# A change to a kernel

A Trainium2 kernel in raw Bass. Each change is traced through the code before it is run; then its result is given, and at the end why.

## The inputs

From the reference program:

~~~python
D_MODEL = 1024
BATCH = 1
SEQ = 2048
DEPTH = 2
CHUNK = 64
D_MIX = D_MODEL
N_GROUPS = 4
GROUP_W = D_MIX // N_GROUPS
HEAD_DIM = 64
N_HEADS_G = GROUP_W // HEAD_DIM
FOX_BLOCK = 128
SWA_WINDOW = 128
SWA_CHUNKS = SWA_WINDOW // CHUNK
SWA_KV_HEADS = 2
KV_W = SWA_KV_HEADS * HEAD_DIM
RWKV_LORA = 64
RWKV_PRE = 3 * GROUP_W + 2 * RWKV_LORA
CONV_WIDTH = 3
ROPE_THETA = 10000.0
EPS = 1e-6
RWKV_LN_EPS = 64e-5
IN_COLS = (GROUP_W, GROUP_W, GROUP_W, N_HEADS_G, GROUP_W,
           RWKV_PRE, GROUP_W,
           GROUP_W, KV_W, KV_W, GROUP_W,
           GROUP_W, GROUP_W, GROUP_W, GROUP_W)
D_IN = 3 * GROUP_W + N_HEADS_G + GROUP_W + RWKV_PRE + GROUP_W + GROUP_W + 2 * KV_W + GROUP_W + 4 * GROUP_W
kernel_name = "hybrid_fox_rwkv7_swa_shortconv_trunk"
_drawn_inputs = setup_inputs
def setup_inputs(seed: int = 0) -> dict:
    key = jax.random.key(seed)
    ks = jax.random.split(key, 24)
    f32 = jnp.float32
    L = DEPTH
    def nrm(k, shape, scale):
        return jax.random.normal(k, shape, f32) * scale
    return {
        "x": nrm(ks[0], (BATCH, SEQ, D_MODEL), 1.0),
        "norm_g": 1.0 + nrm(ks[1], (L, D_MODEL), 0.02),
        "w_in": nrm(ks[2], (L, D_MODEL, D_IN), D_MODEL ** -0.5),
        "fox_b_f": 2.0 + nrm(ks[3], (L, N_HEADS_G), 0.5),
        "fox_q_norm": 1.0 + nrm(ks[4], (L, HEAD_DIM), 0.02),
        "fox_k_norm": 1.0 + nrm(ks[5], (L, HEAD_DIM), 0.02),
        "rwkv_mu": jax.random.uniform(ks[6], (L, RWKV_PRE), f32),
        "rwkv_w0": -3.0 + nrm(ks[7], (L, GROUP_W), 0.5),
        "rwkv_w_up": nrm(ks[8], (L, RWKV_LORA, GROUP_W), 0.1 * RWKV_LORA ** -0.5),
        "rwkv_a0": nrm(ks[9], (L, GROUP_W), 0.1),
        "rwkv_a_up": nrm(ks[10], (L, RWKV_LORA, GROUP_W), 0.5 * RWKV_LORA ** -0.5),
        "rwkv_k_k": 0.85 + nrm(ks[11], (L, GROUP_W), 0.05),
        "rwkv_k_a": 1.0 + nrm(ks[12], (L, GROUP_W), 0.05),
        "rwkv_r_k": nrm(ks[13], (L, N_HEADS_G, HEAD_DIM), 0.1),
        "rwkv_ln_g": 1.0 + nrm(ks[14], (L, GROUP_W), 0.02),
        "rwkv_ln_b": nrm(ks[15], (L, GROUP_W), 0.02),
        "swa_sinks": nrm(ks[16], (L, N_HEADS_G), 0.5),
        "swa_q_norm": 1.0 + nrm(ks[17], (L, HEAD_DIM), 0.02),
        "swa_k_norm": 1.0 + nrm(ks[18], (L, HEAD_DIM), 0.02),
        "conv_w": nrm(ks[19], (L, CONV_WIDTH, GROUP_W), CONV_WIDTH ** -0.5),
        "w_out": nrm(ks[20], (L, D_MIX, D_MODEL), D_MIX ** -0.5),
    }
def setup_inputs(seed=0):
    import zlib
    import numpy as np
    out = dict(_drawn_inputs(seed))
    spreads = {}
    factors = {'fox_q_norm': 8.0,
     'fox_k_norm': 8.0,
     'rwkv_w_up': 8.0,
     'rwkv_a0': 3.029,
     'rwkv_k_k': 4.39,
     'rwkv_ln_g': 7.222,
     'rwkv_ln_b': 6.724,
     'swa_sinks': 8.0,
     'swa_q_norm': 8.0,
     'swa_k_norm': 8.0}
    for name, (base, spread) in spreads.items():
        noise = np.random.default_rng([zlib.crc32(name.encode()), seed]).standard_normal(out[name].shape)
        drawn = base * np.exp(spread * noise) if base else spread * noise
        out[name] = __import__('jax').numpy.asarray(drawn.astype(out[name].dtype))
    for name, factor in factors.items():
        out[name] = (out[name] * factor).astype(out[name].dtype)
    return out
~~~

## The kernel

This version passes the check below. Parts that the changes do not touch are left out, as marked.

~~~python
import concourse.bass as bass
from concourse import mybir
from contextlib import ExitStack
import numpy as np
F32 = mybir.dt.float32
F32R = mybir.dt.float32r
BF16 = mybir.dt.bfloat16
ALU = mybir.AluOpType
ACT = mybir.ActivationFunctionType
AX = mybir.AxisListType
L, T, DM = 2, 2048, 1024
GW, HD, NH = 256, 64, 4
DIN = 3972
KC = DM // 128
TB = 512
NB = T // TB
NT = T // 128
PAD = 64
CH = 64
R_FQ, R_FK, R_FV, R_FF, R_FG = 0, 256, 512, 768, 772
R_PRE, R_RG, R_SQ, R_SK, R_SV, R_SG = 1028, 1924, 2180, 2436, 2564, 2692
R_CB, R_CC, R_CX, R_CG = 2948, 3204, 3460, 3716
C_NG, C_MU, C_W0, C_A0, C_KK, C_KA, C_RK, C_LG, C_LB = 0, 8, 15, 17, 19, 21, 23, 25, 27
C_GN, C_CW, C_SINK, C_BF, NPAR = 29, 36, 42, 46, 47
# ... lines 25 to 27 left out
EPS, LN_EPS = 1e-6, 64e-5
CDEC = -0.5 * float(np.exp(-0.5))
class Phase:
    def __init__(self, nc, ctx, name):
        self.nc, self.ctx, self.name = nc, ctx, name
        self.sems = []
        ctx.callback(self.close)
    def close(self):
        self.nc.clear_and_free_semaphores(self.sems)
        self.nc.all_engine_barrier(sem_only=True)
    def sb(self, n, shape, dt=F32):
        return self.ctx.enter_context(self.nc.sbuf_tensor(f"{self.name}_{n}", shape, dt))
    def ps(self, n, shape, dt=F32):
        return self.ctx.enter_context(self.nc.psum_tensor(f"{self.name}_{n}", shape, dt))
    def sem(self, n):
        self.sems.append(self.nc.alloc_semaphore(f"{self.name}_{n}"))
        return self.sems[-1]
# ... lines 45 to 121 stand in the diff
        self.raw = P.sb("raw", [128, KC, 128])
        self.w_hi = [P.sb(f"w_hi{q}", [128, KC, 128], F32R) for q in range(2)]
        self.w_lo = [P.sb(f"w_lo{q}", [128, KC, 128], F32R) for q in range(2)]
        self.stage = [P.sb(f"stage{q}", [128, TB]) for q in range(2)]
        self.acc = [P.ps(f"acc{q}", [128, TB]) for q in range(2)]
        self.raw_in, self.raw_free, self.whi_rdy = P.sem("raw_in"), P.sem("raw_free"), P.sem("whi_rdy")
        self.w_rdy, self.w_free, self.acc_rdy, self.acc_free, self.stage_rdy, self.stage_st = (
            [P.sem(f"{n}{q}") for q in range(2)] for n in ("w_rdy", "w_free", "acc_rdy", "acc_free", "stage_rdy", "stage_st"))
    def act_start(self, act, first=0):
        act.sem_inc(self.raw_free, 1)
        act.sem_inc(self.w_free[first], 1)
        for q in range(2):
            act.sem_inc(self.acc_free[q], 1)
            act.sem_inc(self.stage_st[q], 16)
    def act_load(self, act, r, m=128):
        act.wait_ge(self.raw_free, 1)
        act.sem_inc(self.raw_free, -1)
        act.dma_start(self.raw[:, :, 0:m], self.wl[:, bass.ds(r, m)].rearrange("(k p) c -> p k c", p=128)).then_inc(self.raw_in, 16)
    def act_split(self, act, q, m=128):
        act.wait_ge(self.raw_in, 16)
        act.sem_inc(self.raw_in, -16)
        act.wait_ge(self.w_free[q], 1)
        act.sem_inc(self.w_free[q], -1)
        self.nc.scalar.activation(self.w_hi[q][:, :, 0:m], self.raw[:, :, 0:m], ACT.Copy).then_inc(self.whi_rdy, 1)
    def pool_weights(self, pool, q, m=128):
        pool.wait_ge(self.whi_rdy, 1)
# ... lines 148 to 247 stand in the diff
                    J.act_load(act, follows)
# ... lines 249 to 288 stand in the diff
            tiles(pe, body)
# ... lines 290 to 314 stand in the diff
            tiles(v, body)
PREP_FILL = (("th", 16), ("lora", 24), ("ssk", 20), ("bs", 36))
SCAN_FILL = (("tok", 7), ("p2", 5), ("s3", 5), ("s4", 4), ("s5", 5), ("s6", 5), ("s7", 6), ("s8", 5), ("s9", 6), ("wz", 6), ("g", 8), ("c0", 10), ("c1", 10), ("y", 14))
assert sum(n for _, n in PREP_FILL) == sum(n for _, n in SCAN_FILL) == 3 * KC * NB
def units_done(plan, stage):
    unit, before = 3 * KC, 0
    for name, n in plan:
        if name == stage:
            return range(before // unit, (before + n) // unit)
# ... lines 324 to 330 stand in the diff
        assert NU == (R_FF + GW) // 128 and NU % 2 == 0
        pars, half = P.sb("pars", [128, NPAR]), P.sb("half", [128, NPAR])
# ... lines 333 to 342 left out
        s = {n: P.sem(n) for n in names}
        p_in, pre_free = ([P.sem(f"{n}{q}") for q in two] for n in ("p_in", "pre_free"))
        J = Projector(P, nc, l, w_in, h_hi, h_lo, projT)
        block = ctx.enter_context(nc.Block())
# ... lines 347 to 355 left out
        def _(sp):
# ... lines 357 to 360 left out
            def load(i, q):
                sp.wait_ge(pre_free[q], 1)
                sp.sem_inc(pre_free[q], -1)
                sp.dma_start(pre[q][:], projT[R_PRE:R_PRE + 896, bass.ds(i * PB + (PAD - 1), PB + 1)].rearrange("(k p) t -> p k t", p=128)).then_inc(p_in[q], 16)
            def put(i, n, buf, sem):
                sp.dma_start(rw[n * GW:(n + 1) * GW, bass.ds(i * PB, PB)].rearrange("(k p) t -> p k t", p=128), buf).then_inc(sem, 16)
            def body(i, q, row, follows):
                if follows is not None:
                    load(i + 1, 1 - q)
                sp.wait_ge(s["v_rdy"], 1)
                sp.sem_inc(s["v_rdy"], -1)
                put(i, 4, xs[:, 4:6, :], s["v_st"])
                J.sp_store(sp, row, 0)
                J.sp_store(sp, row, 1)
                sp.wait_ge(s["out_rdy"], 1)
                sp.sem_inc(s["out_rdy"], -1)
                for n, buf in ((0, ta), (1, tr), (2, tb), (3, tk_), (5, bv)):
                    put(i, n, buf[:], s["out_st"])
                J.sp_store(sp, row, 2)
                J.sp_store(sp, row, 3)
# ... lines 381 to 454 left out
        def _(act):
            A = nc.scalar.activation
            C = nc.scalar.copy
# ... lines 458 to 495 left out
        def _(pool):
            units(pool, lambda i, q, row, follows: J.pool_weights(pool, q))
        @block.tensor
        def _(pe):
            M = nc.tensor.matmul
            pe.wait_ge(s["c_in"], 64)
            def body(i, q, row, follows):
# ... lines 503 to 523 left out
                for p in two:
                    ins = M(pb[:, p, :], bones[:], rk[:, p, :], start=True, stop=True)
                ins.then_inc(s["bs_rdy"], 1)
                fill("bs")
# ... lines 528 to 534 stand in the diff
        md, mb_, mk_, eye = P.sb("md", [128, 3, 64]), P.sb("mb", [128, 2, 64]), P.sb("mk", [128, 2, 64]), P.sb("eye", [128, 64])
        cr = [P.sb(f"cr{e}", [128, NH, 4, 64]) for e in two]
        bt, kt = ([P.sb(f"{n}{e}", [128, NH, 64]) for e in two] for n in ("bt", "kt"))
        nat = [P.sb(f"nat{e}", [128, 4, 2, 128]) for e in two]
        pe_all = P.sb("pend", [128, NH, T // CH])
        aq = P.sb("aq", [128, NH, 2, 64])
# ... lines 541 to 543 left out
        p2, p4, p8, x1, xn, yy = (P.sb(n, [128, NH, 64]) for n in ("p2", "p4", "p8", "x1", "xn", "yy"))
# ... lines 545 to 549 left out
        J = Projector(P, nc, l, w_in, h_hi, h_lo, projT)
# ... lines 551 to 554 left out
        sems = ("c_in", "n_rdy", "mb", "mk", "tok", "d_rdy", "p2_m", "p2t_m", "p2_a", "p2_d", "ak_rdy", "tok_ev", "s3a", "s3d", "p4_a", "x2_d", "s4a", "s4d", "p8_a", "x3_d",
                "q_m", "q_a", "s5", "x4", "s6a", "s6d", "x4_a", "y_d", "s7", "x5", "s8a", "s8d", "x5_a", "y2_d", "s9", "x6", "wz_m", "wz_d", "g_m", "g_d", "s_m", "s_d", "s2_m", "s2_d", "y_m", "yt_a", "yt_m", "y_a", "y_ev", "y_st", "i_ok")
        s = {n: P.sem(n) for n in sems}
        i_in, in_free = [P.sem(f"i_in{e}") for e in two], [P.sem(f"in_free{e}") for e in two]
        block = ctx.enter_context(nc.Block())
        def take(eng, sem, n=1):
# ... lines 561 to 567 left out
        def _(sp):
# ... lines 569 to 574 left out
            def load(t, e):
                take(sp, in_free[e], 2)
                for n, buf, slot in ((0, cr[e], (0, 3)), (1, cr[e], (1, 2)), (2, bt[e], None), (3, kt[e], None)):
                    for c in two:
                        src = rw[n * GW:(n + 1) * GW, bass.ds(t * 128 + 64 * c, 64)].rearrange("(h c) t -> c h t", c=64)
                        sp.dma_start(buf[half[c]] if slot is None else buf[half[c], :, slot[c], :], src).then_inc(i_in[e], 16)
                for j, n in enumerate((0, 2, 3, 4)):
                    sp.dma_start(nat[e][:, j], rw[n * GW:(n + 1) * GW, bass.ds(t * 128, 128)].rearrange("(k p) t -> p k t", p=128)).then_inc(i_in[e], 16)
            def store(t, row, e):
                for b in range(NB):
                    if b == NB - 1:
                        take(sp, s["y_a"])
                        sp.dma_start(mixT[GW:2 * GW, bass.ds(t * 128, 128)].rearrange("(k p) t -> p k t", p=128), yst[:]).then_inc(s["y_st"], 16)
                    J.sp_store(sp, row, b)
# ... lines 589 to 600 left out
        def _(pool):
            tiles(pool, lambda t, row, e: J.pool_weights(pool, e))
# ... lines 603 to 743 left out
        def _(act):
# ... lines 745 to 748 left out
            C = nc.scalar.copy
# ... lines 750 to 798 left out
            J.act_load(act, R_RG)
            J.act_split(act, 0)
            with act.Fori(0, NT // 2 - 1) as i:
                for e in two:
                    body(i * 2 + e, i * 256 + (R_RG + (1 + e) * 128), e)
            body(NT - 2, DIN - 128, 0)
# ... lines 805 to 811 stand in the diff
        stores = [j for j, turn in steps if turn or not tiles[j][1]]
        pars, gsc = P.sb("pars", [128, NPAR]), P.sb("gsc", [128, NX])
        gather, spread = P.sb("gather", [128, NX, NR]), P.sb("spread", [NR, NX, 128])
        perm = P.sb("perm", [128, 128])
        cs = P.sb("cs", [128, 2, T])
        x = [P.sb(f"x{j}", [128, T]) for j in range(NX)]
        sq = [P.sb(f"sq{q}", [128, T]) for q in range(2)]
        rs, sw = P.sb("rs", [NR, T]), P.sb("sw", [128, T])
# ... lines 820 to 822 left out
        s = {n: P.sem(n) for n in names}
        x_in = [P.sem(f"x_in{j}") for j in range(NX)]
        sq_rdy, sq_free = ([P.sem(f"{n}{q}") for q in range(2)] for n in ("sq_rdy", "sq_free"))
        block = ctx.enter_context(nc.Block())
# ... lines 827 to 841 left out
                sp.sem_inc(s["o_rdy"], -1)
                sp.dma_start(projT[tiles[j][0]:tiles[j][0] + 128, PAD:PAD + T], x[j][:]).then_inc(s["st"], 16)
# ... lines 844 to 846 left out
        def _(act):
            A = nc.scalar.activation
# ... lines 849 to 856 left out
                    act.sem_inc(s["z_rdy"], -1)
# ... lines 858 to 882 left out
            pe.sem_inc(s["r_rdy"], -1)
# ... lines 884 to 893 left out
        def _(v):
# ... lines 895 to 900 left out
            V.scalar_tensor_tensor(g[:], f[:], -1.0, f[:], ALU.mult, ALU.max).then_inc(s["z_rdy"], 1)
# ... lines 902 to 916 left out
            v.sem_inc(s["ss_rdy"], -1)
            V.tensor_scalar(rs[:], bk[0][0:NR, :], 1.0 / HD, EPS, ALU.mult, ALU.add).then_inc(s["v_rdy"], 1)
            v.drain().then_inc(s["bk_free"], 2)
            for n, (j, turn) in enumerate(steps):
                v.wait_ge(s["bk_rdy"], 1)
                v.sem_inc(s["bk_rdy"], -1)
                if turn:
# ... lines 924 to 927 left out
                    V.tensor_tensor(sw[:], bk[n % 2][:], cs[:, 1, :], ALU.mult).then_inc(s["bk_free"], 1)
                    V.tensor_tensor(x[j][:], x[j][:], cs[:, 0, :], ALU.mult)
                    v.drain()
                    V.tensor_tensor(x[j][:], x[j][:], sw[:], ALU.add).then_inc(s["o_rdy"], 1)
                else:
                    V.scalar_tensor_tensor(x[j][:], x[j][:], gsc[:, j:j + 1], bk[n % 2][:], ALU.mult, ALU.mult).then_inc(s["bk_free"], 1)
                    if not tiles[j][1]:
# ... lines 935 to 941 stand in the diff
        KX = HD + 3
        ident, cm = P.sb("ident", [128, 128]), P.sb("cm", [128, 128])
        identb, cmb = P.sb("identb", [128, 128], BF16), P.sb("cmb", [128, 128], BF16)
        ones = P.sb("ones", [128, HD])
# ... lines 946 to 964 left out
        block = ctx.enter_context(nc.Block())
# ... lines 966 to 1005 left out
            def store(R):
                p, Q = R // NQ, R % NQ
                sp.wait_ge(s["yo_rdy"], R + 1)
                sp.dma_start(mixT[2 * p * HD:2 * p * HD + 128, Q * TB:(Q + 1) * TB], yo[:, R % 2]).then_inc(yo_st[R % 2], 16)
# ... lines 1010 to 1186 left out
                    V.tensor_reduce(LS[:, :, HD + 2:KX].rearrange("p (h t) o -> p h (t o)", h=2), nm[p][:, :, QT * Q:QT * Q + QT, 0:Q + 1], AX.X, ALU.min).then_inc(s["x_rdy"], 1)
# ... lines 1188 to 1205 left out
        def _(act):
            A = nc.scalar.activation
# ... lines 1208 to 1217 left out
            for k, R, x in order:
# ... lines 1219 to 1230 left out
                if k == "l":
                    for h in two:
                        act.wait_ge(s["lt_rdy"], lt_n[k, R, h])
                        A(Q2[p][h][HD:KX, c], LT[HD:KX, :], ACT.Copy).then_inc(s["lt_free"], 1)
                    act.drain().then_inc(s["l_rdy"], 1)
                if k == "m":
# ... lines 1237 to 1242 left out
                    for h in two:
                        act.wait_ge(s["t_rdy"], 2 * nt + 1 + h)
                        A(prob[nt % NP][:, h, lo:TB], ST[h][:, lo:TB], ACT.Exp).then_inc(s["p_rdy"], 1)
                    nt += 1
                if k == "u":
# ... lines 1248 to 1254 stand in the diff
        NG = T // CH // GC
        GT = GC * CH
        ident, pars = P.sb("ident", [128, 128]), P.sb("pars", [128, NPAR])
# ... lines 1258 to 1262 left out
        pt = P.sb("pt", [128, 2, GC, 128])
# ... lines 1264 to 1273 left out
        block = ctx.enter_context(nc.Block())
        @block.sync
        def _(sp):
            sp.dma_start(ident[:], consts[:, 0:128]).then_inc(s["c_in"], 16)
            sp.dma_start(pars[:], lay(par, l)).then_inc(s["c_in"], 16)
            for b in range(NB):
                cols = slice(b * TB + (PAD if b else 0), PAD + (b + 1) * TB)
# ... lines 1281 to 1297 left out
        def _(pool):
            def normalise(j):
                e = j % 2
                pool.wait_ge(s["l_rdy"], j + 1)
                nc.gpsimd.tensor_tensor(pr[e][:], pr[e][:], ls[e][:].rearrange("p g (n o) -> p g n o", o=1).to_broadcast([128, 2, GC, 128]), ALU.mult).then_inc(s["p_rdy"], 1)
                pool.drain()
            for n in range(2 * KC):
                if n % 2 == 0:
                    normalise(n // 2)
                hi, lo = (w[:, n // 2, n % 2 * TB:(n % 2 + 1) * TB] for w in (wo_hi, wo_lo))
                pool.wait_ge(raw_in[n % 2], 16 * (n // 2 + 1))
                nc.gpsimd.tensor_copy(hi, raw[n % 2][:])
                pool.drain()
                nc.gpsimd.tensor_tensor(lo, raw[n % 2][:], hi.bitcast(F32), ALU.subtract).then_inc(raw_free[n % 2], 1)
                pool.drain()
# ... lines 1313 to 1400 left out
        def _(act):
            A, C = nc.scalar.activation, nc.scalar.copy
            act.wait_ge(s["c_rdy"], 1)
            def exps(j):
                e = j % 2
                act.wait_ge(s["x_rdy"], j + 1)
                A(pr[e][:], pr[e][:], ACT.Exp)
                A(es[e][:], es[e][:], ACT.Exp)
                act.drain().then_inc(s["e_rdy"], 1)
            exps(0)
            for j in range(NG):
                if j + 1 < NG:
                    exps(j + 1)
                act.wait_ge(s["t_rdy"], j + 1)
                if j > 0:
                    act.wait_ge(s["o_rdy"], j)
                C(pt[:], PT[:]).then_inc(s["t_ev"], 1)
                act.wait_ge(s["o_rdy"], j + 1)
# ... lines 1419 to 1427 stand in the diff
        g = P.sb("g", [128, KC, TB])
        cv = [P.sb(f"cv{q}", [128, 3, 2, TB + 2]) for q in two]
        bv = [P.sb(f"bv{q}", [128, 2, TB]) for q in two]
        th, sq = P.sb("th", [128, KC, TB]), P.sb("sq", [128, 2, TB])
        m_hi, m_lo = P.sb("m_hi", [128, KC, TB], F32R), P.sb("m_lo", [128, KC, TB], F32R)
        stage = [P.sb(f"stage{q}", [128, TB]) for q in two]
        pm, pv = P.ps("pm", [128, 2, TB]), P.ps("pv", [128, 2, TB])
        NA = 4
        acc = [P.ps(f"acc{q}", [128, TB]) for q in range(NA)]
        names = ("c_in", "th_rdy", "u_rdy", "pm_rdy", "sq_rdy", "pv_rdy", "v_rdy", "r_rdy", "mix_rdy", "hi_rdy", "lo_rdy", "m_free", "g_in", "g_free")
        s = {n: P.sem(n) for n in names}
        acc_rdy, acc_free = ([P.sem(f"{n}{q}") for q in range(NA)] for n in ("acc_rdy", "acc_free"))
        cv_in, y_in, y_free, stage_in, stage_rdy, stage_st = (
            [P.sem(f"{n}{q}") for q in two] for n in ("cv_in", "y_in", "y_free", "stage_in", "stage_rdy", "stage_st"))
        block = ctx.enter_context(nc.Block())
# ... lines 1443 to 1450 left out
        def _(sp):
            sp.dma_start(pars[:], lay(par, l)).then_inc(s["c_in"], 16)
            sp.dma_start(bones[:], consts[:, 256:384]).then_inc(s["c_in"], 16)
            def load_block(i, q):
                cols = bass.ds(i * TB, TB)
                sp.wait_ge(y_free[q], 1)
                sp.sem_inc(y_free[q], -1)
                for n, r in enumerate((R_CB, R_CC, R_CX)):
                    sp.dma_start(cv[q][:, n], projT[r:r + GW, bass.ds(i * TB + (PAD - 2), TB + 2)].rearrange("(k p) t -> p k t", p=128)).then_inc(cv_in[q], 16)
                sp.dma_start(y[q][:, 0:6, :], mixT[0:768, cols].rearrange("(k p) t -> p k t", p=128)).then_inc(y_in[q], 16)
                sp.dma_start(bv[q][:], rw[5 * GW:6 * GW, cols].rearrange("(k p) t -> p k t", p=128)).then_inc(y_in[q], 16)
            def load_gates(i):
                sp.wait_ge(s["g_free"], 1)
                sp.sem_inc(s["g_free"], -1)
                for n, r in enumerate((R_FG, R_RG, R_SG, R_CG)):
                    sp.dma_start(g[:, 2 * n:2 * n + 2, :], projT[r:r + GW, bass.ds(i * TB + PAD, TB)].rearrange("(k p) t -> p k t", p=128)).then_inc(s["g_in"], 16)
            load_block(0, 0)
# ... lines 1468 to 1490 stand in the diff
        @block.scalar
        def _(act):
            A = nc.scalar.activation
            def gates():
                act.wait_ge(s["g_in"], 64)
                act.sem_inc(s["g_in"], -64)
                A(th[:], g[:], ACT.Tanh, scale=0.5).then_inc(s["th_rdy"], 1)
# ... lines 1498 to 1501 left out
                A(sq[:], sq[:], ACT.Exp, scale=-0.5).then_inc(s["r_rdy"], 1)
            act.sem_inc(s["g_free"], 1)
            gates()
            def body(i, q, follows, load):
                act.wait_ge(s["mix_rdy"], 1)
                act.sem_inc(s["mix_rdy"], -1)
                if follows:
                    act.sem_inc(s["g_free"], 1)
                for c in range(0, KC, 2):
                    act.wait_ge(s["m_free"], 1)
                    act.sem_inc(s["m_free"], -1)
                    A(m_hi[:, c:c + 2, :], y[q][:, c:c + 2, :], ACT.Copy).then_inc(s["hi_rdy"], 1)
                if follows:
                    gates()
            blocks(act, body)
        @block.gpsimd
        def _(pool):
            for q in two:
                pool.sem_inc(y_free[q], 1)
            def body(i, q, follows, load):
                for c in range(0, KC, 2):
                    pool.wait_ge(s["hi_rdy"], 1)
                    pool.sem_inc(s["hi_rdy"], -1)
                    nc.gpsimd.tensor_tensor(m_lo[:, c:c + 2, :], y[q][:, c:c + 2, :], m_hi[:, c:c + 2, :].bitcast(F32), ALU.subtract).then_inc(s["lo_rdy"], 1)
                pool.drain().then_inc(y_free[q], 1)
            blocks(pool, body)
        @block.tensor
        def _(pe):
            M = nc.tensor.matmul
# ... lines 1531 to 1537 left out
            def head_squares():
                pe.wait_ge(s["sq_rdy"], 1)
                pe.sem_inc(s["sq_rdy"], -1)
                for p in two:
                    ins = M(pv[:, p, :], bones[:], sq[:, p, :], start=True, stop=True)
                ins.then_inc(s["pv_rdy"], 1)
            head_sums(0)
            head_squares()
            pe.sem_inc(s["m_free"], KC // 2 - 1)
# ... lines 1547 to 1564 stand in the diff
                    if d == 0 and follows:
                        head_sums(1 - q)
# ... lines 1567 to 1570 left out
        def _(v):
            V = nc.vector
            v.wait_ge(s["c_in"], 32)
            for q in two:
                v.sem_inc(stage_st[q], 16)
            for q in range(NA):
                v.sem_inc(acc_free[q], 1)
# ... lines 1578 to 1610 left out
                V.tensor_tensor(sq[:], y_[:, 2:4, :], y_[:, 2:4, :], ALU.mult).then_inc(s["sq_rdy"], 1)
# ... lines 1612 to 1624 left out
                v.sem_inc(s["r_rdy"], -1)
# ... lines 1626 to 1639 left out
            def body(i, q, follows, load):
                if follows:
                    mix(1 - q, add_x)
                else:
                    for d in range(KC):
                        add_x(d)
            blocks(v, body)
# ... lines 1647 to 1667 stand in the diff
    same = lambda n: (i[:, None] // n) == (i[None, :] // n)
    reset = np.tile(np.where(np.arange(TB) % CH == 0, 0.0, 1.0), (128, 1))
# ... lines 1670 to 1675 left out
    consts = np.concatenate([eye, np.ones((128, 128)), same(64), reset, perm, causal, gather.reshape(128, -1), spread.reshape(128, -1)], 1)
# ... lines 1677 to 1694 left out
def pack_parameters(a):
    def cols(n):
# ... lines 1697 to 1707 left out
def kernel(**inputs):
# ... lines 1709 to 1711 left out
    consts, masks, rope = constants()
# ... lines 1713 to 1723 left out
~~~

## The check

Each version is built for the chip and then run in the instruction-level simulator with its race detector on. The run must end, and the outputs must be finite and agree with the reference within bounds. A version can fail by a data race, a semaphore race, a deadlock, NaN or inf, wrong values, a read of memory that it has not written, or a refusal by the build. The simulator fills memory that was never written with NaN and refuses most reads of bytes that still belong to an earlier tile.

## Change 1, to the kernel above

~~~diff
--- before.py
+++ after.py
@@ -45,77 +45,6 @@
 def lay(t, l):
     v = t[bass.ds(l, 1)]
     return v.rearrange("a p n -> (a p) n")
-def phase_transpose(nc, consts, source, target, projT=None):
-    with ExitStack() as ctx:
-        to_channels = projT is not None
-        P = Phase(nc, ctx, "lx" if to_channels else "sx")
-        two = range(2)
-        ident = P.sb("ident", [128, 128])
-        xin, xo = ([P.sb(f"{n}{q}", [128, KC, 128]) for q in two] for n in ("xin", "xo"))
-        zero = P.sb("zero", [128, PAD])
-        pt = [P.ps(f"pt{q}", [128, KC, 128]) for q in two]
-        c_in, z_rdy, z_st = (P.sem(n) for n in ("c_in", "z_rdy", "z_st"))
-        x_in, x_free, t_done, t_free, o_rdy, st = ([P.sem(f"{n}{q}") for q in two] for n in ("x_in", "x_free", "t_done", "t_free", "o_rdy", "st"))
-        block = ctx.enter_context(nc.Block())
-        def tile(x, t, channels):
-            if channels:
-                return x[:, bass.ds(t * 128, 128)].rearrange("(k p) t -> p k t", p=128)
-            return x[bass.ds(t * 128, 128), :].rearrange("p (k c) -> p k c", k=KC)
-        @block.sync
-        def _(sp):
-            sp.dma_start(ident[:], consts[:, 0:128]).then_inc(c_in, 16)
-            def load(t, q):
-                sp.wait_ge(x_free[q], 1)
-                sp.sem_inc(x_free[q], -1)
-                sp.dma_start(xin[q][:], tile(source, t, not to_channels)).then_inc(x_in[q], 16)
-            def store(t, q):
-                sp.wait_ge(o_rdy[q], 1)
-                sp.sem_inc(o_rdy[q], -1)
-                sp.dma_start(tile(target, t, to_channels), xo[q][:]).then_inc(st[q], 16)
-            load(0, 0)
-            with sp.Fori(0, NT // 2 - 1) as i:
-                for q in two:
-                    load(i * 2 + (1 + q), 1 - q)
-                    store(i * 2 + q, q)
-            load(NT - 1, 1)
-            for q in two:
-                store(NT - 2 + q, q)
-            if to_channels:
-                sp.wait_ge(z_rdy, 1)
-                for r in range(R_PRE, DIN, 128):
-                    sp.dma_start(projT[r:r + 128, 0:PAD], zero[0:min(128, DIN - r), :]).then_inc(z_st, 16)
-                sp.wait_ge(z_st, 16 * len(range(R_PRE, DIN, 128)))
-            for q in two:
-                sp.wait_ge(st[q], 16)
-        @block.tensor
-        def _(pe):
-            pe.wait_ge(c_in, 16)
-            with pe.Fori(0, NT // 2) as i:
-                for q in two:
-                    pe.wait_ge(x_in[q], 16)
-                    pe.sem_inc(x_in[q], -16)
-                    pe.wait_ge(t_free[q], 1)
-                    pe.sem_inc(t_free[q], -1)
-                    for k in range(KC):
-                        ins = nc.tensor.transpose(pt[q][:, k, :], xin[q][:, k, :], ident[:])
-                    ins.then_inc(t_done[q], 1)
-        @block.vector
-        def _(v):
-            if to_channels:
-                nc.vector.memset(zero[:], 0.0).then_inc(z_rdy, 1)
-            for q in two:
-                v.sem_inc(x_free[q], 1)
-                v.sem_inc(t_free[q], 1)
-                v.sem_inc(st[q], 16)
-            with v.Fori(0, NT // 2) as i:
-                for q in two:
-                    v.wait_ge(t_done[q], 1)
-                    v.sem_inc(t_done[q], -1)
-                    v.sem_inc(x_free[q], 1)
-                    v.wait_ge(st[q], 16)
-                    v.sem_inc(st[q], -16)
-                    nc.vector.tensor_copy(xo[q][:], pt[q][:]).then_inc(o_rdy[q], 1)
-                    v.drain().then_inc(t_free[q], 1)
 class Projector:
     def __init__(self, P, nc, l, w_in, h_hi, h_lo, projT):
         self.nc, self.wl, self.h_hi, self.h_lo, self.projT = nc, lay(w_in, l), h_hi, h_lo, projT
@@ -148,100 +77,120 @@
         pool.sem_inc(self.whi_rdy, -1)
         self.nc.gpsimd.tensor_tensor(self.w_lo[q][:, :, 0:m], self.raw[:, :, 0:m], self.w_hi[q][:, :, 0:m].bitcast(F32), ALU.subtract).then_inc(self.w_rdy[q], 1)
         pool.drain().then_inc(self.raw_free, 1)
-    def pe_tile(self, pe, q, m=128):
+    def pe_tile(self, pe, q, m=128, par=None, frees=0):
         M = self.nc.tensor.matmul
         pe.wait_ge(self.w_rdy[q], 1)
         pe.sem_inc(self.w_rdy[q], -1)
         for b in range(NB):
-            pe.wait_ge(self.acc_free[b % 2], 1)
-            pe.sem_inc(self.acc_free[b % 2], -1)
-            cols, acc = slice(b * TB, (b + 1) * TB), self.acc[b % 2][0:m, :]
+            e = b % 2 if par is None else par
+            pe.wait_ge(self.acc_free[e], 1)
+            pe.sem_inc(self.acc_free[e], -1)
+            cols, acc = slice(b * TB, (b + 1) * TB), self.acc[e][0:m, :]
             for k in range(KC):
                 ins = M(acc, self.w_hi[q][:, k, 0:m], self.h_hi[:, k, cols], start=(k == 0), stop=False)
-                if b == 0 and k == 0:
+                if b == frees and k == 0:
                     ins.then_inc(self.w_free[1 - q], 1)
                 yield
                 M(acc, self.w_hi[q][:, k, 0:m], self.h_lo[:, k, cols], start=False, stop=False)
                 yield
                 ins = M(acc, self.w_lo[q][:, k, 0:m], self.h_hi[:, k, cols], start=False, stop=(k == KC - 1))
                 if k == KC - 1:
-                    ins.then_inc(self.acc_rdy[b % 2], 1)
+                    ins.then_inc(self.acc_rdy[e], 1)
                 yield
-    def evacuate(self, eng, copy, b, m=128):
-        eng.wait_ge(self.acc_rdy[b % 2], 1)
-        eng.sem_inc(self.acc_rdy[b % 2], -1)
-        eng.wait_ge(self.stage_st[b % 2], 16)
-        eng.sem_inc(self.stage_st[b % 2], -16)
-        copy(self.stage[b % 2][0:m, :], self.acc[b % 2][0:m, :]).then_inc(self.stage_rdy[b % 2], 1)
-        eng.drain().then_inc(self.acc_free[b % 2], 1)
-    def sp_store(self, sp, r, b, m=128):
-        sp.wait_ge(self.stage_rdy[b % 2], 1)
-        sp.sem_inc(self.stage_rdy[b % 2], -1)
-        sp.dma_start(self.projT[bass.ds(r, m), PAD + b * TB:PAD + (b + 1) * TB], self.stage[b % 2][0:m, :]).then_inc(self.stage_st[b % 2], 16)
-def phase_project(nc, l, xT, w_in, par, consts, projT, h_hi, h_lo):
+    def evacuate(self, eng, copy, b, m=128, par=None):
+        e = b % 2 if par is None else par
+        eng.wait_ge(self.acc_rdy[e], 1)
+        eng.sem_inc(self.acc_rdy[e], -1)
+        eng.wait_ge(self.stage_st[e], 16)
+        eng.sem_inc(self.stage_st[e], -16)
+        copy(self.stage[e][0:m, :], self.acc[e][0:m, :]).then_inc(self.stage_rdy[e], 1)
+        eng.drain().then_inc(self.acc_free[e], 1)
+    def sp_store(self, sp, r, b, m=128, par=None):
+        e = b % 2 if par is None else par
+        sp.wait_ge(self.stage_rdy[e], 1)
+        sp.sem_inc(self.stage_rdy[e], -1)
+        sp.dma_start(self.projT[bass.ds(r, m), PAD + b * TB:PAD + (b + 1) * TB], self.stage[e][0:m, :]).then_inc(self.stage_st[e], 16)
+def phase_project(nc, l, x, w_in, par, consts, projT, h_hi, h_lo):
     with ExitStack() as ctx:
-        P = Phase(nc, ctx, "pj")
-        pars = P.sb("pars", [128, NPAR])
-        ones = P.sb("ones", [128, 128])
-        NX, XB = 4, 256
-        xb = [P.sb(f"xb{q}", [128, KC, XB]) for q in range(NX)]
-        sq, rst = P.sb("sq", [128, KC, XB]), P.sb("rst", [128, XB])
-        ss = P.ps("ss", [128, XB])
-        names = ("c_in", "sq_rdy", "ss_rdy", "ss_free", "var_rdy", "r_rdy", "h_rdy", "hi_rdy", "h_blk")
+        P = Phase(nc, ctx, f"pj{l}")
+        two = range(2)
+        pars, ident = P.sb("pars", [128, NPAR]), P.sb("ident", [128, 128])
+        NX, NG, BT = 4, 3, TB // 128
+        xb = [P.sb(f"xb{q}", [128, DM]) for q in range(NX)]
+        hg = [P.sb(f"hg{q}", [128, KC, 128]) for q in range(NG)]
+        sq, eps = P.sb("sq", [128, DM]), P.sb("eps", [128, 1])
+        ms, rst = P.sb("ms", [128, NT]), P.sb("rst", [128, NT])
+        NZ = (R_RG - R_PRE) // 128
+        zero = P.sb("zero", [128, NZ, PAD])
+        pt = [P.ps(f"pt{q}", [128, KC, 128]) for q in two]
+        names = ("c_in", "c_rdy", "z_st", "r_rdy", "x_rdy", "pt_rdy", "hg_rdy", "hi_rdy", "lo_rdy")
         s = {n: P.sem(n) for n in names}
-        x_in, x_free = ([P.sem(f"{n}{q}") for q in range(NX)] for n in ("x_in", "x_free"))
+        x_in = [P.sem(f"x_in{q}") for q in range(NX)]
         J = Projector(P, nc, l, w_in, h_hi, h_lo, projT)
         block = ctx.enter_context(nc.Block())
-        HK = KC // 2
-        NBX = T // XB
-        assert (R_RG - R_PRE) % 256 == 128 and TB == 2 * XB
+        rows = [(R_FF, NH), (R_PRE, 128)]
+        assert NZ == 7
         def tiles(eng, body):
-            with eng.Fori(0, (R_RG - R_PRE) // 256) as i:
-                for q in range(2):
-                    body(i * 256 + (R_PRE + 128 * q), q, i * 256 + (R_PRE + 128 * (q + 1)))
+            with eng.Fori(0, 2) as i:
+                for q in two:
+                    body(i * 256 + (R_PRE + 128 * (q + 1)), 1 - q, i * 256 + (R_PRE + 128 * (q + 2)))
+            body(R_RG - 256, 1, R_RG - 128)
             body(R_RG - 128, 0, None)
         @block.sync
         def _(sp):
+            def load(t):
+                if t >= NX:
+                    sp.wait_ge(s["pt_rdy"], t - NX + 1)
+                sp.dma_start(xb[t % NX][:], x[t * 128:(t + 1) * 128, :]).then_inc(x_in[t % NX], 16)
+            load(0)
+            sp.dma_start(ident[:], consts[:, 0:128]).then_inc(s["c_in"], 16)
             sp.dma_start(pars[:], lay(par, l)).then_inc(s["c_in"], 16)
-            sp.dma_start(ones[:], consts[:, 128:256]).then_inc(s["c_in"], 16)
-            for i in range(NBX):
-                sp.wait_ge(x_free[i % NX], 1)
-                sp.sem_inc(x_free[i % NX], -1)
-                sp.dma_start(xb[i % NX][:], xT[:, i * XB:(i + 1) * XB].rearrange("(k p) t -> p k t", p=128)).then_inc(x_in[i % NX], 16)
-            for b in range(NB):
-                J.sp_store(sp, R_FF, b, NH)
+            nz = 0
+            for t in range(1, NT + 8):
+                if t < NT:
+                    load(t)
+                if t == NX and l == 0:
+                    sp.wait_ge(s["c_rdy"], 1)
+                    for r0, r1 in ((R_PRE, R_RG), (R_SK, R_SG), (R_CB, R_CG)):
+                        sp.dma_start(projT[r0:r1, 0:PAD].rearrange("(k p) t -> p k t", p=128), zero[:, 0:(r1 - r0) // 128, :]).then_inc(s["z_st"], 16)
+                        nz += 16
+                for n in two:
+                    b = (t - 9 - 2 * n) // BT
+                    if t == BT * b + 9 + 2 * n and 0 <= b < NB:
+                        J.sp_store(sp, rows[n][0], b, rows[n][1], n)
             def body(row, q, follows):
                 for b in range(NB):
                     J.sp_store(sp, row, b)
             tiles(sp, body)
-            for q in range(2):
+            for q in two:
                 sp.wait_ge(J.stage_st[q], 16)
+            if nz:
+                sp.wait_ge(s["z_st"], nz)
         @block.scalar
         def _(act):
             A = nc.scalar.activation
-            J.act_start(act, 1)
-            def square(i):
-                act.wait_ge(x_in[i % NX], 16)
-                act.sem_inc(x_in[i % NX], -16)
-                A(sq[:], xb[i % NX][:], ACT.Square).then_inc(s["sq_rdy"], 1)
-            square(0)
+            nc.scalar.preload_act_table_set("natural_log_exp_and_others")
+            J.act_start(act, 0)
+            act.sem_inc(J.w_free[1], 1)
             J.act_load(act, R_FF, NH)
-            for i in range(NBX):
-                act.wait_ge(s["var_rdy"], 1)
-                act.sem_inc(s["var_rdy"], -1)
-                if i + 1 < NBX:
-                    square(i + 1)
-                A(rst[:], rst[:], ACT.Ln)
-                act.drain()
-                A(rst[:], rst[:], ACT.Exp, scale=-0.5).then_inc(s["r_rdy"], 1)
-                for c in (0, HK):
-                    act.wait_ge(s["h_rdy"], 1)
-                    act.sem_inc(s["h_rdy"], -1)
-                    A(h_hi[:, c:c + HK, i * XB:(i + 1) * XB], xb[i % NX][:, c:c + HK, :], ACT.Copy).then_inc(s["hi_rdy"], 1)
-                if i == 0:
+            act.wait_ge(s["c_rdy"], 1)
+            for t in range(NT + 2):
+                if t < NT:
+                    act.wait_ge(x_in[t % NX], 16 * (t // NX + 1))
+                    A(sq[:], xb[t % NX][:], ACT.Square, accum_out=ms[:, t:t + 1])
+                    act.drain()
+                    A(rst[:, t:t + 1], ms[:, t:t + 1], ACT.Ln, bias=eps[:], scale=1.0 / DM)
+                    act.drain()
+                    A(rst[:, t:t + 1], rst[:, t:t + 1], ACT.Exp, scale=-0.5).then_inc(s["r_rdy"], 1)
+                if t > 1:
+                    act.wait_ge(s["hg_rdy"], t - 1)
+                    A(h_hi[:, :, (t - 2) * 128:(t - 1) * 128], hg[(t - 2) % NG][:], ACT.Copy).then_inc(s["hi_rdy"], 1)
+                if t == 1:
                     J.act_split(act, 1, NH)
-                if i == 1:
                     J.act_load(act, R_PRE)
+                if t == 3:
+                    J.act_split(act, 0)
+                    J.act_load(act, R_PRE + 128)
             def body(row, q, follows):
                 J.act_split(act, q)
                 if follows is not None:
@@ -249,40 +198,38 @@
             tiles(act, body)
         @block.gpsimd
         def _(pool):
-            for q in range(NX):
-                pool.sem_inc(x_free[q], 1)
-            for i in range(NBX):
-                for c in (0, HK):
-                    dst = slice(i * XB, (i + 1) * XB)
-                    pool.wait_ge(s["hi_rdy"], 1)
-                    pool.sem_inc(s["hi_rdy"], -1)
-                    ins = nc.gpsimd.tensor_tensor(h_lo[:, c:c + HK, dst], xb[i % NX][:, c:c + HK, :], h_hi[:, c:c + HK, dst].bitcast(F32), ALU.subtract)
-                ins.then_inc(x_free[i % NX], 1)
-                if i % 2 == 1:
-                    pool.drain().then_inc(s["h_blk"], 1)
-                if i == 0:
+            for t in range(NT):
+                cols = slice(t * 128, (t + 1) * 128)
+                pool.wait_ge(s["hi_rdy"], t + 1)
+                nc.gpsimd.tensor_tensor(h_lo[:, :, cols], hg[t % NG][:], h_hi[:, :, cols].bitcast(F32), ALU.subtract)
+                pool.drain().then_inc(s["lo_rdy"], 1)
+                if t == 0:
                     J.pool_weights(pool, 1, NH)
+                if t == 1:
+                    J.pool_weights(pool, 0)
             tiles(pool, lambda row, q, follows: J.pool_weights(pool, q))
         @block.tensor
         def _(pe):
             pe.wait_ge(s["c_in"], 32)
-            gates = J.pe_tile(pe, 1, NH)
-            def gate_block():
-                pe.wait_ge(s["h_blk"], 1)
-                pe.sem_inc(s["h_blk"], -1)
-                for _ in range(3 * KC):
-                    next(gates)
-            for i in range(NBX):
-                pe.wait_ge(s["sq_rdy"], 1)
-                pe.sem_inc(s["sq_rdy"], -1)
-                pe.wait_ge(s["ss_free"], 1)
-                pe.sem_inc(s["ss_free"], -1)
+            def turn(t):
+                pe.wait_ge(s["x_rdy"], t + 1)
+                if t > 1:
+                    pe.wait_ge(s["hg_rdy"], t - 1)
                 for k in range(KC):
-                    ins = nc.tensor.matmul(ss[:], ones[:], sq[:, k, :], start=(k == 0), stop=(k == KC - 1))
-                ins.then_inc(s["ss_rdy"], 1)
-                if i % 2 == 1 and i > 1:
-                    gate_block()
-            gate_block()
+                    ins = nc.tensor.transpose(pt[t % 2][:, k, :], xb[t % NX][:, k * 128:(k + 1) * 128], ident[:])
+                ins.then_inc(s["pt_rdy"], 1)
+            for t in range(BT):
+                turn(t)
+            gates, first = J.pe_tile(pe, 1, NH, 0, None), J.pe_tile(pe, 0, 128, 1, NB - 1)
+            for b in range(NB):
+                pe.wait_ge(s["lo_rdy"], BT * (b + 1))
+                for i in range(BT):
+                    if b + 1 < NB:
+                        turn(BT * (b + 1) + i)
+                    for _ in range(3 * KC // 2):
+                        next(gates if i < 2 else first)
+            for _ in first:
+                pass
             def body(row, q, follows):
                 for _ in J.pe_tile(pe, q):
                     pass
@@ -290,25 +237,25 @@
         @block.vector
         def _(v):
             V = nc.vector
+            V.memset(eps[:], EPS)
+            V.memset(zero[:], 0.0)
+            v.drain().then_inc(s["c_rdy"], 1)
             v.wait_ge(s["c_in"], 32)
-            v.sem_inc(s["ss_free"], 1)
-            for i in range(NBX):
-                x = xb[i % NX]
-                v.wait_ge(s["ss_rdy"], 1)
-                v.sem_inc(s["ss_rdy"], -1)
-                v.drain()
-                V.tensor_scalar(rst[:], ss[:], 1.0 / DM, EPS, ALU.mult, ALU.add).then_inc(s["var_rdy"], 1)
-                v.drain().then_inc(s["ss_free"], 1)
-                v.wait_ge(s["r_rdy"], 1)
-                v.sem_inc(s["r_rdy"], -1)
-                for k in range(KC):
-                    ins = V.scalar_tensor_tensor(x[:, k, :], x[:, k, :], pars[:, C_NG + k:C_NG + k + 1], rst[:], ALU.mult, ALU.mult)
-                    if k % HK == HK - 1:
-                        ins.then_inc(s["h_rdy"], 1)
-                if i % 2 == 0 and i > 2:
-                    J.evacuate(v, V.tensor_copy, i // 2 - 2, NH)
-            for b in range(NB - 2, NB):
-                J.evacuate(v, V.tensor_copy, b, NH)
+            gain = pars[:, C_NG:C_NG + KC].rearrange("p (k o) -> p k o", o=1).to_broadcast([128, KC, 128])
+            for t in range(NT + 3):
+                if t < NT:
+                    v.wait_ge(s["r_rdy"], t + 1)
+                    V.tensor_scalar(xb[t % NX][:], xb[t % NX][:], rst[:, t:t + 1], None, ALU.mult).then_inc(s["x_rdy"], 1)
+                if 0 < t <= NT:
+                    v.wait_ge(s["pt_rdy"], t)
+                    if t > NG:
+                        v.wait_ge(s["lo_rdy"], t - NG)
+                    V.tensor_tensor(hg[(t - 1) % NG][:], pt[(t - 1) % 2][:], gain, ALU.mult).then_inc(s["hg_rdy"], 1)
+                for n in two:
+                    b = (t - 6 - 2 * n) // BT
+                    if t == BT * b + 6 + 2 * n and 0 <= b < NB:
+                        J.evacuate(v, V.tensor_copy, b, rows[n][1], n)
+            J.evacuate(v, V.tensor_copy, NB - 1, 128, 1)
             def body(row, q, follows):
                 for b in range(NB):
                     J.evacuate(v, V.tensor_copy, b)
@@ -324,7 +271,7 @@
         before += n
 def phase_rwkv_prep(nc, l, projT, par, lora, consts, rw, pend, w_in, h_hi, h_lo):
     with ExitStack() as ctx:
-        P = Phase(nc, ctx, "rp")
+        P = Phase(nc, ctx, f"rp{l}")
         two = range(2)
         PB = 256
         NU = T // PB
@@ -528,7 +475,7 @@
             units(pe, body)
 def phase_rwkv_scan(nc, l, rw, pend, consts, masks, mixT, w_in, projT, h_hi, h_lo):
     with ExitStack() as ctx:
-        P = Phase(nc, ctx, "rs")
+        P = Phase(nc, ctx, f"rs{l}")
         two = range(2)
         half = [slice(0, 64), slice(64, 128)]
         ident = P.sb("ident", [128, 128])
@@ -805,7 +752,7 @@
             body(NT - 1, None, 1)
 def phase_head_norm(nc, l, projT, par, consts, rope, fa):
     with ExitStack() as ctx:
-        P = Phase(nc, ctx, "hn")
+        P = Phase(nc, ctx, f"hn{l}")
         tiles = [(r * 128, False) for r in range(4)] + [(R_SQ + r * 128, True) for r in range(3)]
         NX, NR = len(tiles), 2 * len(tiles)
         steps = [(4, False), (0, False), (4, True), (5, False), (1, False), (5, True), (6, False), (2, False), (6, True), (3, False)]
@@ -935,7 +882,7 @@
                         v.drain().then_inc(s["o_rdy"], 1)
 def phase_fox(nc, l, projT, fa, consts, mixT):
     with ExitStack() as ctx:
-        P = Phase(nc, ctx, "fx")
+        P = Phase(nc, ctx, f"fx{l}")
         two = range(2)
         NQ, QT = T // TB, TB // 128
         NR = 2 * NQ
@@ -1248,7 +1195,7 @@
                     inverse(R)
 def phase_swa(nc, l, projT, par, consts, masks, mixT, w_out, wo_hi, wo_lo):
     with ExitStack() as ctx:
-        P = Phase(nc, ctx, "sw")
+        P = Phase(nc, ctx, f"sw{l}")
         two = range(2)
         half = [slice(0, 64), slice(64, 128)]
         GC = 4
@@ -1419,9 +1366,9 @@
                 if j > 1:
                     act.wait_ge(yo_st[j % 2], 32 * (j // 2))
                 C(yo[j % 2][:].rearrange("p q n t -> p n q t"), O[:]).then_inc(s["o_ev"], 1)
-def phase_out(nc, l, projT, rw, par, consts, mixT, xT, wo_hi, wo_lo):
+def phase_out(nc, l, projT, rw, par, consts, mixT, source, target, wo_hi, wo_lo):
     with ExitStack() as ctx:
-        P = Phase(nc, ctx, "ou")
+        P = Phase(nc, ctx, f"ou{l}")
         two = range(2)
         pars, bones = P.sb("pars", [128, NPAR]), P.sb("bones", [128, 128])
         y = [P.sb(f"y{q}", [128, KC, TB]) for q in two]
@@ -1468,23 +1415,24 @@
             load_gates(0)
             load_block(1, 1)
             def body(i, q, follows, load):
-                cols = bass.ds(i * TB, TB)
                 if follows:
                     load_gates(i + 1)
+                def part(x, d):
+                    return x[bass.ds(i * TB + d // 2 * 128, 128), d % 2 * TB:(d % 2 + 1) * TB]
                 for d in range(KC):
                     e = d % 2
                     sp.wait_ge(stage_st[e], 16)
                     sp.sem_inc(stage_st[e], -16)
-                    sp.dma_start(stage[e][:], xT[d * 128:(d + 1) * 128, cols]).then_inc(stage_in[e], 16)
+                    sp.dma_start(stage[e][:], part(source, d)).then_inc(stage_in[e], 16)
                     if d == 2 and load:
                         load_block(i + 2, q)
                     if d > 0:
                         sp.wait_ge(stage_rdy[1 - e], 1)
                         sp.sem_inc(stage_rdy[1 - e], -1)
-                        sp.dma_start(xT[(d - 1) * 128:d * 128, cols], stage[1 - e][:]).then_inc(stage_st[1 - e], 16)
+                        sp.dma_start(part(target, d - 1), stage[1 - e][:]).then_inc(stage_st[1 - e], 16)
                 sp.wait_ge(stage_rdy[1], 1)
                 sp.sem_inc(stage_rdy[1], -1)
-                sp.dma_start(xT[(KC - 1) * 128:KC * 128, cols], stage[1][:]).then_inc(stage_st[1], 16)
+                sp.dma_start(part(target, KC - 1), stage[1][:]).then_inc(stage_st[1], 16)
             blocks(sp, body)
             for q in two:
                 sp.wait_ge(stage_st[q], 16)
@@ -1547,18 +1495,18 @@
             def body(i, q, follows, load):
                 for d in range(KC):
                     a = acc[d % NA]
-                    cs = slice(d * 128, (d + 1) * 128)
+                    rows, cs = slice(d // 2 * 128, (d // 2 + 1) * 128), slice(d % 2 * TB, (d % 2 + 1) * TB)
                     pe.wait_ge(acc_free[d % NA], 1)
                     pe.sem_inc(acc_free[d % NA], -1)
                     for k in range(KC):
                         if d == 0 and k % 2 == 0:
                             pe.wait_ge(s["lo_rdy"], 1)
                             pe.sem_inc(s["lo_rdy"], -1)
-                        ins = M(a[:], wo_hi[:, k, cs], m_hi[:, k, :], start=(k == 0), stop=False)
+                        ins = M(a[:], m_hi[:, k, rows], wo_hi[:, k, cs], start=(k == 0), stop=False)
                         if d == 0 and k == 0:
                             ins.then_inc(s["m_free"], 1)
-                        M(a[:], wo_hi[:, k, cs], m_lo[:, k, :], start=False, stop=False)
-                        ins = M(a[:], wo_lo[:, k, cs], m_hi[:, k, :], start=False, stop=(k == KC - 1))
+                        M(a[:], m_lo[:, k, rows], wo_hi[:, k, cs], start=False, stop=False)
+                        ins = M(a[:], m_hi[:, k, rows], wo_lo[:, k, cs], start=False, stop=(k == KC - 1))
                         if d == KC - 1 and k % 2 == 1 and k < KC - 1:
                             ins.then_inc(s["m_free"], 1)
                     ins.then_inc(acc_rdy[d % NA], 1)
@@ -1647,21 +1595,20 @@
 def hybrid_trunk(nc, x, w_in, w_out, par, lora, consts, masks, rope, out, layers=L, debug=None):
     def dram(n, shape):
         return nc.dram_tensor(n, shape, F32, kind="ExternalOutput" if debug else "Internal").ap()
-    xT, mixT = dram("xT", (DM, T)), dram("mixT", (DM, T))
+    x1, mixT = dram("x1", (T, DM)), dram("mixT", (DM, T))
     projT = dram("projT", (DIN, PAD + T))
     rw, pend, fa = dram("rw", (6 * GW, T)), dram("pend", (GW, T // CH)), dram("fa", (4 * NH, T))
-    phase_transpose(nc, consts, x, xT, projT)
-    with nc.Fori(0, layers) as l:
-        with nc.sbuf_tensor("h_hi", [128, KC, T], F32R) as h_hi, nc.sbuf_tensor("h_lo", [128, KC, T], F32R) as h_lo:
-            phase_project(nc, l, xT, w_in, par, consts, projT, h_hi, h_lo)
+    for l in range(layers):
+        source, target = (x if l == 0 else x1), (out if l == layers - 1 else x1)
+        with nc.sbuf_tensor(f"h_hi{l}", [128, KC, T], F32R) as h_hi, nc.sbuf_tensor(f"h_lo{l}", [128, KC, T], F32R) as h_lo:
+            phase_project(nc, l, source, w_in, par, consts, projT, h_hi, h_lo)
             phase_rwkv_prep(nc, l, projT, par, lora, consts, rw, pend, w_in, h_hi, h_lo)
             phase_rwkv_scan(nc, l, rw, pend, consts, masks, mixT, w_in, projT, h_hi, h_lo)
         phase_head_norm(nc, l, projT, par, consts, rope, fa)
         phase_fox(nc, l, projT, fa, consts, mixT)
-        with nc.sbuf_tensor("wo_hi", [128, KC, DM], F32R) as wo_hi, nc.sbuf_tensor("wo_lo", [128, KC, DM], F32R) as wo_lo:
+        with nc.sbuf_tensor(f"wo_hi{l}", [128, KC, DM], F32R) as wo_hi, nc.sbuf_tensor(f"wo_lo{l}", [128, KC, DM], F32R) as wo_lo:
             phase_swa(nc, l, projT, par, consts, masks, mixT, w_out, wo_hi, wo_lo)
-            phase_out(nc, l, projT, rw, par, consts, mixT, xT, wo_hi, wo_lo)
-    phase_transpose(nc, consts, xT, out)
+            phase_out(nc, l, projT, rw, par, consts, mixT, source, target, wo_hi, wo_lo)
 def constants():
     i = np.arange(128)
     eye = np.eye(128)
~~~

### Trace

1. The diff, hunk by hunk.
 - `phase_transpose` is removed, and with it `xT`, its load and its projT zeroing.
 - `pe_tile`, `evacuate` and `sp_store` gain `par` (fixed acc/stage index), and `pe_tile` gains `frees` (the block that raises `w_free`).
 - `phase_project` is rewritten: `xb` [128,1024] ×4, `hg` ×3, `pt` in PSUM ×2, `zero`, `ms`, `rst`, `eps`; semaphores `r_rdy`, `x_rdy`, `pt_rdy`, `hg_rdy`, `hi_rdy`, `lo_rdy` count up without being lowered.
 - Its ScalarE, GpSimd, TensorE and VectorE bodies, with their Projector calls, are all reordered.
 - Phase names and `h_hi`, `h_lo`, `wo_hi`, `wo_lo` carry the layer; the layer loop becomes a Python `range`.
 - `phase_out` swaps matmul operands and uses token-row `source`/`target`.

2. Space. `h_hi` and `h_lo` take 64 KiB each per partition. The Projector takes 4 + 8 + 8 + 4 = 24 KiB. The phase takes 16 (`xb`) + 12 (`hg`) + 4 (`sq`) + 1.75 (`zero`) plus under 2 KiB. The sum is about 188 KiB, well below the 208 KiB usable. In PSUM, each `pt` is 8·128·4 = 4 KiB, two banks; two of them plus two `acc` make 6 of 8 banks. Space is not the fault.

3. Loads. `load(t)` for t ≥ 4 waits `pt_rdy` ≥ t-3, which is the last transpose of tile t-4. The Trainium skill's TensorE page has matmuls completing in program order, so all eight are done. Square and the in-place scaling of tile t-4 precede through `r_rdy` and `x_rdy`. Only one load per `x_in[q]` is open, so 16·(t//4+1) means the right one. At the last trip, t=15 waits `pt_rdy` 12. The slots are safe.

4. `eps` and `zero`: VectorE writes both, then `v.drain().then_inc(s["c_rdy"], 1)`. ScalarE waits `c_rdy` before Ln's bias, and SP waits it before the zero stores. The three zeroed ranges are 7, 2 and 6 tiles of 128 rows, covering the printed early-column readers R_PRE and the conv rows; the swa load lines are left out.

5. ScalarE's first trips and the weight handshake. Is there a raw buffer free each time `act_load` asks? `act_start` gives `raw_free` = 1. Before the loop, `J.act_load(act, R_FF, NH)` passes `act.wait_ge(self.raw_free, 1)` and lowers it to 0; the DMA raises `raw_in` to 16.
 - t=0: `x_in[0]` ≥ 16, Square, Ln, Exp, `r_rdy` = 1. `if t > 1` is false, and so is `if t == 1`.
 - t=1: `x_in[1]` ≥ 16, the same three, `r_rdy` = 2. `if t > 1` is false, so no h_hi copy is issued and `hi_rdy` stays 0. Then `J.act_split(act, 1, NH)`: `raw_in` 16 passes and falls to 0; `w_free[1]` was raised by `act.sem_inc(J.w_free[1], 1)` and passes; the copy to `w_hi[1]` raises `whi_rdy` to 1. Next comes `J.act_load(act, R_PRE)`, whose first line is `act.wait_ge(self.raw_free, 1)` with `raw_free` at 0.

6. Who raises `raw_free`? Besides `act_start`, only `pool.drain().then_inc(self.raw_free, 1)` at the end of `pool_weights`. GpSimd's program starts at t=0 with `pool.wait_ge(s["hi_rdy"], t + 1)`, that is `hi_rdy` ≥ 1, then the h_lo subtraction, then a drain, and only then `if t == 0: J.pool_weights(pool, 1, NH)`. So the first raise of `raw_free` follows `hi_rdy` ≥ 1.

7. Who raises `hi_rdy`? Only ScalarE's `A(h_hi[...], hg[(t - 2) % NG][:], ACT.Copy).then_inc(s["hi_rdy"], 1)` under `if t > 1`, first at t=2. ScalarE reaches t=2 only after the `act_load` at t=1. The cycle is: ScalarE at t=1 needs `raw_free`; GpSimd at t=0 needs `hi_rdy`; `hi_rdy` needs ScalarE at t=2.

8. Could an engine pass its wait some other way? The Trainium skill's overview gives each engine its own instruction stream and program counter, with semaphores between them, so nothing on ScalarE's stream behind that wait can start. In the old code the h_hi copies of block 0 came ahead of `act_split` at i=0, and `act_load(R_PRE)` came at i=1 after two `hi_rdy` raises, so GpSimd was released. That separation is gone: the diff drops `if i == 1:` and puts split and load together under `if t == 1:`. The cycle stands on every schedule.

9. The other engines then stop too. VectorE scales tiles 0 and 1, turns tile 0 into `hg[0]` after `pt_rdy` 1, then waits `r_rdy` ≥ 3 at t=2, which never comes. TensorE finishes turn(1) and waits `x_rdy` ≥ 3. SP issues loads 1 to 3; at t=4 `pt_rdy` ≥ 1 lets load 4 go, the zero stores go, load 5 passes at `pt_rdy` 2, and load 6 waits for 3.

10. Is anything worse met earlier? The in-place scaling waits `r_rdy`, raised by Exp after Square on the same engine with drains between. The `gain` operand is SBUF beside a PSUM `pt`, one PSUM input, as the PSUM page allows. Transposes write fp32 into 128-column pieces, four to a bank, and `hg` reads a `pt` only after the last one. No conflict comes before the stop.

11. Remaining places, briefly. With gates on par 0 and first on par 1, 24 yields per block fall as 12+12 at i<2 and i≥2. Evacuations at t=6,10,14,18 and 8,12,16 plus one after the loop match four blocks each, and stores at 9..21 and 11..23 fit `range(1, 24)`. In `phase_out`, d=0..7 covers four row groups by two column halves, with token rows as output partitions, matching `part`. These agree.

12. Weighing: the cycle among `raw_free`, `hi_rdy` and ScalarE's own order in the first project phase is certain and is met within two tiles, before any output is written. The forecast is a deadlock.

Verdict before the run: it deadlocks (chance of passing: 3 in 100).

### Result

The version deadlocked.

~~~text
DeadlockException: Deadlock detected!
simulate(): machine quiescent with 11 timeline(s) still parked — deadlock:
  Core 0: PL waits for ACT, ACT waits for PL.
  The program has branches, so an instruction said to be still to come may never run.
  Core 0: PL is stuck at I-417 (TensorTensor, kernel.py:204): pj0_hi_rdy (Sem107) is 0 and must be >= 1. ACT I-251 (Activation, kernel.py:187) would add 1, but comes 7 instructions after I-242, where ACT is stuck; 15 more instructions would add to it.
  Core 0: ACT is stuck at I-242 (EventSemaphore, just before kernel.py:68): pj0_raw_free (Sem114) is 0 and must be >= 1. PL I-422 (Drain, just before kernel.py:204) would add 1, but comes 4 instructions after I-417, where PL is stuck; 5 more instructions would add to it.
  Core 0: SP is stuck at I-67 (DMACopy, kernel.py:144): pj0_pt_rdy (Sem105) is 2 and must be >= 3. PE I-525 (Matmult, kernel.py:219) would add 1, but comes 8 instructions after I-517, where PE is stuck; 13 more instructions would add to it.
  Core 0: PE is stuck at I-517 (EventSema
~~~

## Trying a fix

Steps 5 to 7 found it. `pj0_raw_free` at 0 is ScalarE's own wait inside `J.act_load(act, R_PRE)` at t=1; `pj0_hi_rdy` at 0 is GpSimd's. The load must follow the first `h_hi` copy, at t=2. The message is cut inside TensorE's line.

~~~diff
--- before.py
+++ after.py
@@ -188,4 +188,5 @@
                 if t == 1:
                     J.act_split(act, 1, NH)
+                if t == 2:
                     J.act_load(act, R_PRE)
                 if t == 3:
~~~

At t=2 `hi_rdy` is 1 before ScalarE asks for `raw_free`, so GpSimd reaches `pool_weights(pool, 1, NH)` and raises it. At t=3 the copy raises `hi_rdy` to 2 before the next split and load, which releases GpSimd's t=1. `w_free` stays balanced, because `gates` has `frees=None`. No space changes. The risk is a fault after the stop, in the interleaved evacuations or `phase_out`; their counts agree when recounted. Chance of passing: 86 in 100.

The patched version passed the check.

The run confirms that the stop is gone and that the later evacuations and `phase_out` pass the check, in the simulator, not on a chip. The patch cures the fault. "The load must follow the first `h_hi` copy" is too strong: `J.pool_weights(pool, 1, NH)` ahead of GpSimd's loop waits for `whi_rdy` alone and would also break the cycle.

## Why change 1 failed

The deciding rule comes from the code: in-order streams whose waits form a cycle stop on every schedule. The Trainium skill's architecture page gives each engine its own stream, synchronised only by semaphores, so a chip would hang too. In the earlier passing kernel `act_load(act, R_PRE)` came an iteration after `act_split`, behind the `hi_rdy` raises that GpSimd needed before `pool_weights`.

The trace in hindsight. The forecast was right. Steps 5 to 7 decided it, and step 9's wait on SP matches the message, which is cut before TensorE's count and shows no line for VectorE.

One number is false, in step 8: "at i=1 after two `hi_rdy` raises". The old loop raises twice per block, and block 1's copies also come before `act_load`, so four precede it; two were already enough to release GpSimd. The conclusion stands.

The first run settles the cycle and the engine states in step 9 that it prints. That the buffers fit is borne out by the build, which went through; the run does not give the sum itself. `phase_out` and the later Projector counts were not reached in that run; the patched version keeps them and passes, in the simulator. Step 4 left the swa phase's reader open, because its load lines are left out.

To carry over. When a change reorders one engine's loads, splits and copies, list for each wait what raises it and check that the raising engine's own earlier waits do not need, directly or through other engines, a later instruction of the first engine.
